# A change to a kernel

A Trainium2 kernel in Tile. Each change is traced through the code before it is run; then its result is given, and at the end why.

## The inputs

From the reference program:

~~~python
D_MODEL = 1024
BATCH = 1
SEQ = 256
DEPTH = 2
D_FF = 2816
FFN_RESIDUAL = 0.5
SSD_HEADS = 16
SSD_HEAD_DIM = 64
D_SSM = SSD_HEADS * SSD_HEAD_DIM
SSD_GROUPS = 2
D_STATE = 128
CONV_WIDTH = 4
CHUNK = 128
CONV_CH = D_SSM + 2 * SSD_GROUPS * D_STATE
POOL_WINDOWS = (2, 4, 8, 16)
POOL_GROUP = 256
D_POOL = POOL_GROUP * len(POOL_WINDOWS)
IN_PROJ = D_SSM + CONV_CH + SSD_HEADS + D_POOL
D_MIX_EVEN = D_SSM + D_POOL
ATTN_HEADS = 16
ATTN_KV_HEADS = 4
ATTN_GROUP = ATTN_HEADS // ATTN_KV_HEADS
ATTN_HEAD_DIM = 64
WINDOW = 128
BLOCK = 128
QKV_DIM = (ATTN_HEADS + 2 * ATTN_KV_HEADS) * ATTN_HEAD_DIM
MEM_LEN = 256
MEM_HEADS = 4
MEM_HEAD_DIM = D_MODEL // MEM_HEADS
EPS = 1e-6
N_EVEN = (DEPTH + 1) // 2
N_ODD = DEPTH // 2
kernel_name = "hybrid_ssd_pool_swa_macaron_trunk"
~~~

The reference program's inputs, by name, type and shape:

~~~text
x: float32 [1, 256, 1024]
mem: float32 [1, 256, 1024]
mem_norm: float32 [1024]
mem_wkv: float32 [1024, 2048]
mem_knorm: float32 [256]
ffn1_norm: float32 [2, 1024]
ffn1_wi: float32 [2, 1024, 5632]
ffn1_wo: float32 [2, 2816, 1024]
mix_norm: float32 [2, 1024]
ssd_in_proj: float32 [1, 1024, 3600]
ssd_conv_w: float32 [1, 4, 1536]
ssd_conv_b: float32 [1, 1536]
ssd_dt_bias: float32 [1, 16]
ssd_a_log: float32 [1, 16]
ssd_d: float32 [1, 16]
ssd_norm: float32 [1, 1024]
pool_w: float32 [1, 4, 256, 256]
pool_scale: float32 [1, 1024]
even_out_proj: float32 [1, 2048, 1024]
attn_wqkv: float32 [1, 1024, 1536]
attn_bqkv: float32 [1, 1536]
attn_qnorm: float32 [1, 64]
attn_knorm: float32 [1, 64]
attn_sinks: float32 [1, 16]
attn_wo: float32 [1, 1024, 1024]
attn_bo: float32 [1, 1024]
xattn_norm: float32 [2, 1024]
xattn_wq: float32 [2, 1024, 1024]
xattn_qnorm: float32 [2, 256]
xattn_wo: float32 [2, 1024, 1024]
ffn2_norm: float32 [2, 1024]
ffn2_wi: float32 [2, 1024, 5632]
ffn2_wo: float32 [2, 2816, 1024]
~~~

## The kernel

This version passes the check below. Parts that the changes do not touch are left out, as marked.

~~~python
import math
from contextlib import ExitStack
import concourse.bass as bass
import concourse.tile as tile
from concourse import mybir
from concourse._compat import with_exitstack
F32 = mybir.dt.float32
F32R = mybir.dt.float32r
I32 = mybir.dt.int32
AF = mybir.ActivationFunctionType
ALU = mybir.AluOpType
AX = mybir.AxisListType
PSUM = bass.MemoryType.PSUM
P = 128
D = 1024
NT = 256
KT = 8
DFF = 2816
NFF = 22
# ... lines 20 to 25 stand in the diff
    i = np.arange(P)
    c[:, C_TRI:C_TRI + P] = i[:, None] <= i[None, :]
    dist = i[:, None] + P - np.arange(2 * P)[None, :]
# ... lines 29 to 35 left out
class Trunk:
    def __init__(self, ctx, tc, a):
# ... lines 38 to 43 left out
        self.sp = pool("small", 2)
        self.mm = pool("mm", 4, space=PSUM)
        self.aux = pool("aux", 4, space=PSUM)
    def bank(self, name="mmb"):
        return self.mm.tile([P, 512], F32, tag="mm", name=name)
    def abank(self, name="auxb"):
        return self.aux.tile([P, 512], F32, tag="aux", name=name)
# ... lines 51 to 69 left out
    def plan(self, src, ka, cols, step, perm=None, halves=None):
        self.chunks.append((src, ka, cols, step, perm, halves))
    def start_chunk(self):
# ... lines 73 to 75 left out
        if halves is None:
# ... lines 77 to 83 left out
        def get(k, c, n=P):
            hi, lo = units[k // step]
            return hi[:, k % step, c:c + n], lo[:, k % step, c:c + n]
        self.ready.append(get)
    def take(self):
        while self.started < min(self.taken + 2, len(self.chunks)):
# ... lines 90 to 104 stand in the diff
        self.in_task = True
        due = sorted((t for t in self.tasks if which(t[0])), key=lambda t: t[0])
        self.tasks = [t for t in self.tasks if not which(t[0])]
        for _, fn in due:
            fn()
        self.in_task = False
    def flush(self):
        while self.tasks:
            first = min(t[0] for t in self.tasks)
            self.run_tasks(lambda due: due == first)
    def mm3(self, ps, w, x, start, stop, then=None):
        mm = self.nc.tensor.matmul
        (wh, wl), (xh, xl) = w, x
        mm(ps, lhsT=wh, rhs=xh, start=start, stop=False, skip_group_check=True)
        mm(ps, lhsT=wh, rhs=xl, start=False, stop=False, skip_group_check=True)
        mm(ps, lhsT=wl, rhs=xh, start=False, stop=stop, skip_group_check=True)
        if then:
            then()
# ... lines 123 to 125 left out
    def project(self, groups, late=False, then=None):
        for ks in ((range(6), range(6, 8)) if late else (range(8),)):
            for ps, get, c, first in groups:
                for k in ks:
                    self.mm3(ps, get(k, c), self.hk(k), first and k == 0, k == 7,
                             then if k == 7 and ps is groups[-1][0] else None)
    def rsqrt(self, v, n, y=None):
        nc = self.nc
        if y is None:
            y = self.sp.tile([P, n], F32, tag=f"rsy{n}", name="rsy")
        t = self.sp.tile([P, n], F32, tag=f"rst{n}", name="rst")
# ... lines 137 to 139 left out
                                scalar2=0x5F375A86, op0=ALU.mult, op1=ALU.add)
        for _ in range(3):
            nc.vector.tensor_tensor(out=t, in0=y, in1=y, op=ALU.mult)
# ... lines 143 to 149 stand in the diff
        dg = self.sp.tile([P, 2, P], F32, tag="diag", name="diag", bufs=1) if wide else None
        def sums():
            ps = self.abank("stat")
            for b in range(2):
                nc.tensor.matmul(ps[:, b:b + 1], lhsT=acc[:, b * P:(b + 1) * P], rhs=self.ones[:, 0:1],
                                 start=True, stop=True)
            v = self.sp.tile([P, 2], F32, tag="var", name="var")
            nc.vector.tensor_scalar(out=v, in0=ps[:, 0:2], scalar1=1.0 / n, scalar2=EPS,
                                    op0=ALU.mult, op1=ALU.add)
            self.rsqrt(v, 2, r)
            if wide:
# ... lines 161 to 167 stand in the diff
            bc = self.abank("rbc")
            for b in range(2):
                nc.tensor.matmul(bc[:, b * P:(b + 1) * P], lhsT=self.ones, rhs=dg[:, b, :],
                                 start=True, stop=True)
# ... lines 172 to 178 stand in the diff
        if first:
            nc.scalar.activation(acc, src, AF.Square)
            return
        sq = self.sp.tile([P, NT], F32, tag="sq", name="sq")
        nc.scalar.activation(sq, src, AF.Square)
        nc.vector.tensor_tensor(out=acc, in0=acc, in1=sq, op=ALU.add)
    def x_ready(self, m, gain):
        nc = self.nc
        if gain is None:
            return
        xm = self.x[:, m, :]
        if m == 0:
            self.acc = self.sp.tile([P, NT], F32, tag="acc", name="acc")
        if gain[2]:
            self.square_into(self.acc, xm, m == 0)
            if m == KT - 1:
                self.normalised(gain)
            return
        g = self.col(gain[0], 8 * gain[1] + m)
        nc.scalar.activation(self.h_hi[:, m, :], xm, AF.Identity, scale=g)
        nc.vector.scalar_tensor_tensor(out=self.h_lo[:, m, :], in0=xm, scalar=g,
# ... lines 200 to 206 stand in the diff
            for m in range(KT):
                t = self.sp.tile([P, NT], F32, tag="xn", name="xn")
                nc.vector.scalar_tensor_tensor(out=t, in0=self.x[:, m, :],
                                               scalar=self.col(gain[0], 8 * gain[1] + m), in1=rb,
                                               op0=ALU.mult, op1=ALU.mult)
                nc.scalar.copy(self.h_hi[:, m, :], t)
                nc.vector.tensor_tensor(out=self.h_lo[:, m, :], in0=t, in1=self.h_hi[:, m, :].bitcast(F32),
                                        op=ALU.subtract)
        _, rb = self.rstd(self.acc, D, self.sp, "rbx", then=scale)
    def setup(self):
# ... lines 217 to 219 left out
        xn = self.rawp.tile([P, 2, D], F32, tag="raw", name="xn")
# ... lines 221 to 268 left out
    def turn(self, cols, rows, n):
        ps = self.abank("colT")
        self.nc.tensor.transpose(ps[:, :n], rows[:n, :], self.idn[:n, :n])
        self.nc.vector.tensor_copy(cols, ps[:, :n])
# ... lines 273 to 275 left out
    def first_input(self, xn):
        nc = self.nc
        banks = []
        for q in range(4):
            ps = self.abank("xT")
            banks.append(ps)
# ... lines 282 to 286 left out
            for t in range(2):
# ... lines 288 to 290 left out
                nc.vector.scalar_tensor_tensor(out=self.h_lo[:, m, :], in0=src, scalar=g,
                                               in1=self.h_hi[:, m, :].bitcast(F32),
                                               op0=ALU.mult, op1=ALU.subtract)
        self.start_chunk()
        self.start_chunk()
        acc = self.sp.tile([P, NT], F32, tag="acc", name="acc")
        for q in range(4):
# ... lines 298 to 304 stand in the diff
            self.plan(wi[:, DFF + j * 256:DFF + (j + 1) * 256], KT, 256, 4)
        if last:
            for c in range(2):
                for k0 in range(0, NFF, 4):
                    kn = min(4, NFF - k0)
                    self.plan(wo[k0 * P:(k0 + kn) * P, c * 512:(c + 1) * 512], kn, 512, 2)
            return
        for mp in range(4):
            for k0, kn in ((0, 8), (8, 8), (16, 6)):
                self.plan(wo[k0 * P:(k0 + kn) * P, mp * 256:(mp + 1) * 256], kn, 256, 4)
    def ffn(self, gain, early=None):
        nc = self.nc
        with ExitStack() as es:
            ap = es.enter_context(self.tc.tile_pool(name="ffn", bufs=1, reuse_waits="tile"))
# ... lines 319 to 324 stand in the diff
                grp = [[(banks[t][:, :NT], g, t * P, True), (banks[t][:, NT:], u, t * P, False)]
                       for t in range(2)]
                if j == 0:
                    self.project(grp[0] + grp[1], late=True)
# ... lines 329 to 344 stand in the diff
                if j == 4 and early:
                    early()
            if gain is None:
                return self.ffn_last(a_hi, a_lo, tp)
            for mp in range(4):
                banks = [self.bank(), self.bank()]
                for k0, kn in ((0, 8), (8, 8), (16, 6)):
                    w = self.take()
                    for u in range(0, kn, 4):
                        for t in range(2):
                            for k in range(u, min(u + 4, kn)):
                                f = k0 + k
                                self.mm3(banks[t][:, :NT], w(k, t * P), (a_hi[:, f, :], a_lo[:, f, :]),
                                         f == 0, f == NFF - 1)
                for t in range(2):
                    m = 2 * mp + t
                    nc.vector.scalar_tensor_tensor(out=self.x[:, m, :], in0=banks[t][:, :NT], scalar=0.5,
                                                   in1=self.x[:, m, :], op0=ALU.mult, op1=ALU.add)
                    self.x_ready(m, gain)
    def ffn_last(self, a_hi, a_lo, tp):
        nc = self.nc
        xn = tp.tile([P, 2, D], F32, tag="xn", name="xn", bufs=1)
        def turn(b, q):
            ps = self.abank("xN")
            for m in range(4):
                nc.tensor.transpose(ps[:, m * P:(m + 1) * P],
# ... lines 371 to 377 stand in the diff
                kn = min(4, NFF - k0)
                w = self.take()
                for u in range(0, kn, 2):
                    for b in range(2):
                        for k in range(u, u + 2):
# ... lines 383 to 385 left out
                            for i, (l, r) in enumerate(((a_hi, wh), (a_lo, wh), (a_hi, wl))):
                                nc.tensor.matmul(banks[b], lhsT=l[:, f, tok], rhs=r,
                                                 start=f == 0 and i == 0, stop=f == NFF - 1 and i == 2)
                            self.tick(2)
            for b in range(2):
                o = tp.tile([P, 512], F32, tag="o", name="o")
                nc.vector.scalar_tensor_tensor(out=o, in0=banks[b], scalar=0.5,
                                               in1=xn[:, b, c * 512:(c + 1) * 512], op0=ALU.mult, op1=ALU.add)
                nc.sync.dma_start(out=self.a["out"][0, b * P:(b + 1) * P, c * 512:(c + 1) * 512], in_=o)
    def mixer(self, gain):
        nc, a = self.nc, self.a
        with ExitStack() as es:
            ap = es.enter_context(self.tc.tile_pool(name="mix", bufs=1, reuse_waits="tile"))
            tp = es.enter_context(self.tc.tile_pool(name="mixt", bufs=2, reuse_waits="tile"))
            hs = es.enter_context(ExitStack())
            hp = hs.enter_context(self.tc.tile_pool(name="heads", bufs=1, reuse_waits="tile"))
# ... lines 402 to 430 left out
            bank = lambda: self.bank()[:, :NT]
            d16 = sml("d16", [16, NT])
            st = {}
            def steps():
                st["v"] = self.steps(d16, dtb, expa, sml)
            def decays():
                st["acs"] = self.decays(st["v"][1], sml)
            def cbt():
# ... lines 439 to 447 left out
            def turn(j):
                ps = self.abank("xsN")
                for t in range(2):
                    for c in range(2):
                        nc.tensor.transpose(ps[:, c * 256 + t * P:c * 256 + (t + 1) * P],
                                            y[:, 2 * j + t, c * P:(c + 1) * P], self.idn)
                nc.scalar.copy(xsn[:, :, 256 * j:256 * j + 256], ps.rearrange("p (c n) -> p c n", c=2))
            def decay(j):
                dt = st["v"][0]
                acs, off, at_hi, at_lo = st["acs"]
                for h in (2 * j, 2 * j + 1):
# ... lines 459 to 474 left out
                    st["m", h] = m
            def heads(j):
                ps = self.abank("yps")
                for h in (2 * j, 2 * j + 1):
                    m = st.pop(("m", h))
                    o = ps[64 * (h % 2):64 * (h % 2) + 64, :]
                    nc.tensor.matmul(o[:, :NT], lhsT=xsn[:, 0, h * 64:h * 64 + 64], rhs=m[:, :NT],
                                     start=True, stop=False)
                    nc.tensor.matmul(o[:, P:NT], lhsT=xsn[:, 1, h * 64:h * 64 + 64], rhs=m[:, NT:],
                                     start=False, stop=True)
                nc.vector.scalar_tensor_tensor(out=y[:, j, :], in0=y[:, j, :], scalar=dcol[:, j:j + 1],
                                               in1=ps[:, :NT], op0=ALU.mult, op1=ALU.add)
            def pooled(k, p_hi, p_lo):
                for t in range(2):
                    ps = self.abank("pool")[:, :NT]
                    for q in range(2):
                        w = wpool(2 * k + q, t * P)
# ... lines 492 to 505 stand in the diff
            for ct in range(12):
                if ct % 2 == 0:
                    w = self.take()
                ps = bank()
                self.project([(ps, w, ct % 2 * P, True)])
                conv(ps, ct - 4 if ct >= 4 else ct + 8, y[:, ct - 4, :] if ct >= 4 else bc[:, ct, :])
            wpool = self.take()
            for k in range(4):
                win = 2 << k
                w = self.take()
                p_hi = tp.tile([P, 2, NT], F32R, tag="p_hi", name="p_hi")
                p_lo = tp.tile([P, 2, NT], F32R, tag="p_lo", name="p_lo")
                for t in range(2):
                    ps = bank()
                    self.project([(ps, w, t * P, True)])
                    u = tp.tile([P, NT + 16], F32, tag="pu", name="pu")
                    nc.gpsimd.memset(u[:, :16], 0.0)
                    nc.scalar.copy(u[:, 16:], ps)
                    cur, lo = u, 0
                    for lv in range(k + 1):
                        s = 1 << lv
                        nxt = tp.tile([P, NT + 16], F32, tag=f"pw{lv % 2}", name="pw")
# ... lines 528 to 532 left out
                                            in1=self.cnt[:, k, :win], op=ALU.mult)
                    nc.vector.scalar_tensor_tensor(out=u[:, 16:], in0=cur[:, 16:], scalar=1.0 / win,
                                                   in1=u[:, 16:], op0=ALU.mult, op1=ALU.subtract)
# ... lines 536 to 542 stand in the diff
                                                   scalar=self.col("ssd_norm", f), in1=rb,
                                                   op0=ALU.mult, op1=ALU.mult)
                    nc.scalar.copy(y_hi[:, f, :], y[:, f, :])
                    nc.vector.tensor_tensor(out=y_lo[:, f, :], in0=y[:, f, :], in1=y_hi[:, f, :].bitcast(F32),
                                            op=ALU.subtract)
            rbg = []
            for f in range(8):
# ... lines 550 to 553 left out
                if f % 2 == 0:
                    w = self.take()
                ps = bank()
                self.project([(ps, w, f % 2 * P, True)])
                z = tp.tile([P, NT], F32, tag="z", name="z", bufs=3)
                nc.scalar.activation(z, ps, AF.Silu)
                nc.vector.tensor_tensor(out=y[:, f, :], in0=y[:, f, :], in1=z, op=ALU.mult)
                if f % 4 == 0:
# ... lines 562 to 568 stand in the diff
                self.k_outer(banks, self.take(), [(k, f0 + k) for k in range(2)],
                             lambda f: (p_hi8[:, f, :], p_lo8[:, f, :]), f0 == 0)
            for mt in range(4):
                w = self.take()
                for u in (0, 4):
                    for t in range(2):
                        for k in range(u, u + 4):
                            self.mm3(banks[mt][:, t * NT:(t + 1) * NT], w(k, t * P),
                                     (y_hi[:, k, :], y_lo[:, k, :]), False, k == 7)
                self.add_pair(banks[mt], mt, gain)
    def plan_mixer(self, w_in, pool_w, w_out):
        self.plan(w_in[:, 2560:2688], KT, P, 8)
        cols = [2048, 2304] + [1024 + 256 * j for j in range(4)]
        for c in cols:
            self.plan(w_in[:, c:c + 256], KT, 256, 4)
        self.plan(pool_w.rearrange("g k c -> (g k) c"), 8, 256, 4)
        for c in [2576 + 256 * j for j in range(4)] + [256 * j for j in range(4)]:
            self.plan(w_in[:, c:c + 256], KT, 256, 4)
        for f0 in range(0, 8, 2):
# ... lines 588 to 590 left out
    def k_outer(self, banks, w, ks, kk, first):
        for k, f in ks:
            for m in range(KT):
                self.mm3(banks[m // 2][:, (m % 2) * NT:(m % 2 + 1) * NT], w(k, m * P), kk(f),
                         first and k == 0 and m % 2 == 0, False)
    def add_pair(self, bank, mp, gain, bias=None):
# ... lines 597 to 606 left out
    def steps(self, d16, dtb, expa, sml):
        nc = self.nc
        ps = self.abank("dtT")
# ... lines 610 to 629 left out
    def decays(self, adt, sml):
        nc, V = self.nc, self.nc.vector
        ps = self.abank("acs")
# ... lines 633 to 645 left out
    def put(self, hi, lo, ps, g):
        nc = self.nc
        nc.scalar.activation(hi, ps, AF.Identity, scale=g)
        nc.vector.scalar_tensor_tensor(out=lo, in0=ps, scalar=g, in1=hi.bitcast(F32),
                                       op0=ALU.mult, op1=ALU.subtract)
    def memory_input(self, mp):
        nc = self.nc
        raw = mp.tile([P, 2, D], F32, name="mraw")
        nc.sync.dma_start(out=raw, in_=self.a["mem"].rearrange("o (b p) d -> p (o b) d", p=P))
        self.t_hi, self.t_lo = (mp.tile([P, KT, NT], F32R, name=n) for n in ("t_hi", "t_lo"))
        sq = mp.tile([P, D], F32, name="msq")
# ... lines 657 to 659 left out
        nc.vector.tensor_scalar(out=ss, in0=ss, scalar1=1.0 / D, scalar2=EPS, op0=ALU.mult, op1=ALU.add)
# ... lines 661 to 664 left out
        def turn(m):
            ps = self.abank("memT")
            for b in range(2):
# ... lines 668 to 674 stand in the diff
                self.plan(wkv[k0 * P:(k0 + 4) * P, c * 512:(c + 1) * 512], 4, 512, 2)
    def memory_split(self, kp):
        nc = self.nc
        self.mk_hi, self.mk_lo = (kp.tile([P, 8, NT], F32R, name=n) for n in ("mk_hi", "mk_lo"))
        self.mv_hi, self.mv_lo = (kp.tile([P, 2, D], F32R, name=n) for n in ("mv_hi", "mv_lo"))
        for src, hi, lo in ((self.mk, self.mk_hi, self.mk_lo), (self.mv, self.mv_hi, self.mv_lo)):
            n = src.shape[1] // 2
            for q in (slice(0, n), slice(n, 2 * n)):
                nc.scalar.copy(hi[:, q, :], src[:, q, :])
                nc.vector.tensor_tensor(out=lo[:, q, :], in0=src[:, q, :], in1=hi[:, q, :].bitcast(F32),
                                        op=ALU.subtract)
    def memory(self, kp):
# ... lines 687 to 689 left out
        self.mv = kp.tile([P, 2, D], F32, name="mv")
        with ExitStack() as es:
            tp = es.enter_context(self.tc.tile_pool(name="memt", bufs=2, reuse_waits="tile"))
            for c in range(4):
                banks = [self.bank(), self.bank()]
# ... lines 695 to 704 left out
                ks = tp.tile([P, 4], F32, tag="ks", name="ks")
                junk = tp.tile([P, 256], F32, tag="junk", name="junk")
                for b in range(2):
                    for h in range(2):
                        nc.scalar.activation(junk, banks[b][:, h * 256:(h + 1) * 256], AF.Square,
# ... lines 710 to 712 left out
                kn = tp.tile([P, 2, 512], F32, tag="kn", name="kn")
                for b in range(2):
                    for h in range(2):
                        nc.vector.tensor_scalar(out=kn[:, b, h * 256:(h + 1) * 256],
                                                in0=banks[b][:, h * 256:(h + 1) * 256],
                                                scalar1=rk[:, 2 * b + h:2 * b + h + 1], scalar2=None, op0=ALU.mult)
                def turn(c, kn):
                    for q in range(4):
                        ps = self.abank("kT")
                        for b in range(2):
                            nc.tensor.transpose(ps[:, b * P:(b + 1) * P], kn[:, b, q * P:(q + 1) * P], self.idn)
# ... lines 724 to 730 stand in the diff
            f = k0 + k
            wh, wl = w(k, 0, 512)
            for i, (l, r) in enumerate(((t_hi, wh), (t_lo, wh), (t_hi, wl))):
# ... lines 734 to 736 left out
    def xattn(self, layer, gain):
        nc, a = self.nc, self.a
        with ExitStack() as es:
            ap = es.enter_context(self.tc.tile_pool(name="xat", bufs=1, reuse_waits="tile"))
            tp = es.enter_context(self.tc.tile_pool(name="xatt", bufs=2, reuse_waits="tile"))
# ... lines 742 to 744 left out
            st = {}
            def query(hd, bank):
                if hd == 0:
                    nc.vector.scalar_tensor_tensor(out=r2, in0=self.R, scalar=1.0 / 256, in1=self.R,
                                                   op0=ALU.mult, op1=ALU.mult)
                    nc.vector.tensor_scalar(out=r16, in0=self.R, scalar1=1.0 / 16, scalar2=None, op0=ALU.mult)
                q_hi, q_lo = (tp.tile([P, 2, NT], F32R, tag=n, name=n) for n in ("q_hi", "q_lo"))
                sq = tp.tile([P, 2, NT], F32, tag="qsq", name="qsq")
                for e in range(2):
                    self.put(q_hi[:, e, :], q_lo[:, e, :], bank[:, e * NT:(e + 1) * NT],
                             self.col("xattn_qnorm", 2 * layer + e))
                nc.scalar.activation(sq, bank.rearrange("p (e n) -> p e n", e=2), AF.Square)
                nc.vector.tensor_tensor(out=sq[:, 0, :], in0=sq[:, 0, :], in1=sq[:, 1, :], op=ALU.add)
                st["q", hd] = q_hi, q_lo, sq
            def scores(hd):
# ... lines 760 to 790 left out
            def turn(hd):
                p = st.pop(("p", hd))
                pt = self.abank("pT")
                for b in range(2):
                    for kb in range(2):
                        nc.tensor.transpose(pt[:, kb * NT + b * P:kb * NT + (b + 1) * P],
                                            p[:, b, kb * P:(kb + 1) * P], self.idn)
                p_hi, p_lo = (tp.tile([P, 2, NT], F32R, tag=n, name=n) for n in ("xp_hi", "xp_lo"))
                pt3 = pt.rearrange("p (k n) -> p k n", k=2)
                nc.scalar.copy(p_hi, pt3)
                nc.vector.tensor_tensor(out=p_lo, in0=pt3, in1=p_hi.bitcast(F32), op=ALU.subtract)
                st["pt", hd] = p_hi, p_lo
            def output(hd):
                p_hi, p_lo = st.pop(("pt", hd))
                o = self.abank("oT")
                for e in range(2):
                    cc = slice(hd * 256 + e * P, hd * 256 + (e + 1) * P)
                    for kb in range(2):
                        self.mm3(o[:, e * NT:(e + 1) * NT], (self.mv_hi[:, kb, cc], self.mv_lo[:, kb, cc]),
                                 (p_hi[:, kb, :], p_lo[:, kb, :]), e == 0 and kb == 0, kb == 1)
                o3 = o.rearrange("p (e n) -> p e n", e=2)
# ... lines 812 to 838 stand in the diff
        for f0 in (0, 2):
            self.plan(wo[f0 * P:(f0 + 2) * P, :], 2, D, 1)
        for c in range(2):
            self.plan(wo[4 * P:, c * 512:(c + 1) * 512], 4, 512, 2)
    def last_rows(self, banks, kk, gain, bias=None):
        for c in range(2):
            w = self.take()
            for u in (0, 2):
                for m in range(4):
                    for k in (u, u + 1):
                        self.mm3(banks[2 * c + m // 2][:, m % 2 * NT:(m % 2 + 1) * NT], w(k, m * P),
                                 kk(4 + k), False, k == 3)
                    if u == 2 and m % 2 == 1:
                        self.add_pair(banks[2 * c + m // 2], 2 * c + m // 2, gain, bias)
    def attention(self, gain):
        nc, a = self.nc, self.a
        with ExitStack() as es:
            ap = es.enter_context(self.tc.tile_pool(name="att", bufs=1, reuse_waits="tile"))
            tp = es.enter_context(self.tc.tile_pool(name="attt", bufs=2, reuse_waits="tile"))
# ... lines 858 to 873 left out
            kn = ap.tile([P, 2, NT], F32, name="kn")
            kt = ap.tile([P, 2, NT], F32, name="kt")
            st = {}
            def turn_keys():
                ps = self.abank("kT")
                for c in range(2):
                    for b in range(2):
                        nc.tensor.transpose(ps[:, c * NT + b * P:c * NT + (b + 1) * P],
                                            kn[:, b, c * P:(c + 1) * P], self.idn)
                nc.scalar.activation(kt, ps.rearrange("p (c n) -> p c n", c=2), AF.Identity, scale=gg)
            def keys_values():
                ss = ap.tile([P, 8], F32, name="ss")
                for b in range(2):
                    kv = tp.tile([P, 512], F32, tag="kv", name="kv")
                    nc.vector.scalar_tensor_tensor(out=kv, in0=banks[b], scalar=self.R[:, b:b + 1], in1=bkv,
                                                   op0=ALU.mult, op1=ALU.add)
                    nc.scalar.copy(kn[:, b, :], kv[:, :256])
                    nc.scalar.copy(vn[:, b, :], kv[:, 256:])
                    sq = tp.tile([P, 256], F32, tag="ksq", name="ksq", bufs=1)
                    nc.scalar.activation(sq, kv[:, :256], AF.Square)
                    nc.vector.tensor_reduce(out=ss[:, 4 * b:4 * b + 4],
                                            in_=sq.rearrange("p (h d) -> p h d", d=64), axis=AX.X, op=ALU.add)
                nc.vector.tensor_scalar(out=ss, in0=ss, scalar1=1.0 / 64, scalar2=EPS, op0=ALU.mult, op1=ALU.add)
                rk = self.rsqrt(ss, 8)
                for b in range(2):
# ... lines 899 to 905 stand in the diff
                qt = st["qt", c]
                nc.vector.tensor_tensor(out=qt[:, i, :], in0=bank, in1=self.RB, op=ALU.mult)
                nc.scalar.activation(qt[:, i, :], qt[:, i, :], AF.Identity, bias=self.col("bq", 4 * c + i))
                sq = tp.tile([P, NT], F32, tag="asq", name="asq", bufs=3)
                nc.scalar.activation(sq, qt[:, i, :], AF.Square)
                st["sq", c, i] = sq
            def query_norm(c, i):
                sq = st.pop(("sq", c, i))
                if i % 2 == 0:
                    st["qs", c, i // 2] = tp.tile([P, 2, 4], F32, tag="qs", name="qs")
                qs = st["qs", c, i // 2]
                ps = self.abank("qst")
                for b in range(2):
                    nc.tensor.matmul(ps[:, 2 * b:2 * b + 2], lhsT=sq[:, b * P:(b + 1) * P], rhs=self.blk,
                                     start=True, stop=True)
                nc.vector.tensor_scalar(out=qs[:, :, 2 * (i % 2):2 * (i % 2) + 2],
                                        in0=ps[:, :4].rearrange("p (b h) -> p b h", b=2), scalar1=1.0 / 64,
                                        scalar2=EPS, op0=ALU.mult, op1=ALU.add)
                if i % 2 == 1:
                    rq = self.rsqrt(qs.rearrange("p b n -> p (b n)"), 8)
                    nc.vector.tensor_scalar(out=rq, in0=rq, scalar1=0.125, scalar2=None, op0=ALU.mult)
                    st["rq", c, i // 2] = rq
            def scores(c, g):
# ... lines 929 to 961 left out
                st["s", c, g] = s
            def turn(c, g, n):
                s = st["s", c, g]
                pt = self.abank("pT")
                for q in range(3):
                    nc.tensor.transpose(pt[:, q * P:(q + 1) * P], s[:, n, q * P:(q + 1) * P], self.idn)
                p = tp.tile([P, 384], F32, tag="pT", name="pT", bufs=3)
                nc.scalar.copy(p, pt[:, :384])
                st["p", c, g, n] = p
            def output(c, g, n):
                p, hf = st.pop(("p", c, g, n)), n % 2
                if hf == 0:
                    st["o"] = self.abank("oT")
                o = st["o"]
                vc = slice((2 * c + hf) * 64, (2 * c + hf) * 64 + 64)
                oh = o[64 * hf:64 * hf + 64, :]
                nc.tensor.matmul(oh[:, :NT], lhsT=vn[:, 0, vc], rhs=p[:, :NT], start=True, stop=False)
                nc.tensor.matmul(oh[:, P:NT], lhsT=vn[:, 1, vc], rhs=p[:, NT:], start=False, stop=True)
                if hf == 1:
                    f = 4 * c + 2 * g + n // 2
# ... lines 982 to 993 stand in the diff
            for ks in ((0, 4), (4, 6), (6, 8)):
# ... lines 995 to 1022 stand in the diff
        perm = lambda r: r.rearrange("p (h i d) -> p i h d", h=2, i=4)
        for c in range(2):
            for q in range(2):
                self.plan(wqkv[q * 512:(q + 1) * 512, c * 512:(c + 1) * 512], 4, 512, 2, perm)
        for i0 in (0, 2):
            self.plan(wo, 2, D, 1, None, [(4 * hf + i0) * 64 for hf in range(2)])
        for c in range(2):
            self.plan(wo[:, c * 512:(c + 1) * 512], 4, 512, 2, None, [(8 + 4 * hf) * 64 for hf in range(2)])
# ... lines 1031 to 1037 stand in the diff
        self.plan_mixer(a["ssd_in_proj"][0], a["pool_w"][0], a["even_out_proj"][0])
        self.plan_xattn(a["xattn_wq"][0], a["xattn_wo"][0])
        self.plan_ffn(a["ffn2_wi"][0], a["ffn2_wo"][0])
# ... lines 1041 to 1046 left out
    def blocks(self):
        self.setup()
        g = lambda n, l=0, pre=False: (n, l, pre)
        with ExitStack() as kv:
            with self.tc.tile_pool(name="memf", bufs=1, reuse_waits="tile") as fp:
                with self.tc.tile_pool(name="memin", bufs=1, reuse_waits="tile") as mp:
                    self.ffn(g("mix_norm", 0, True), lambda: self.memory_input(mp))
                    self.memory(fp)
                self.mixer(g("xattn_norm"))
# ... lines 1056 to 1080 left out
    data = {n: _np.ascontiguousarray(inputs[n]) for n in _INS}
# ... lines 1082 to 1092 left out
~~~

## The check

Each version is built for the chip and then run in the instruction-level simulator with its race detector on. The run must end, and the outputs must be finite and agree with the reference within bounds. A version can fail by a data race, a semaphore race, a deadlock, NaN or inf, wrong values, a read of memory that it has not written, or a refusal by the build. The simulator fills memory that was never written with NaN and refuses most reads of bytes that still belong to an earlier tile. Tile gives a tile its slot at its first write; tiles of one tag take their slots in the order in which the code first writes them, while other ready work may be reordered; a deadlock over slots is found when the kernel is built. The race detector takes semaphore waits and drains, with what follows from them, as order. Queue order serves between TensorE's matmuls and transposes, except in the row-tile case below; on another engine it does not order a compute instruction's write after an earlier compute instruction's read, whatever the distance. It also counts as data races, when nothing orders them, two engines on one PSUM bank and 32-partition quadrant, reads included; two matmuls from different row tiles of one tiling mode into one bank and quadrant; and two Pool instructions in which different Q7 cores both read or both write the same 16 partitions, the cores being counted from each operand's start partition. A wait on an engine's compute instruction covers its earlier compute instructions. Most reads of SBUF or PSUM bytes last written under another tensor's name are refused, padding included.

## Change 1, to the kernel above

~~~diff
--- before.py
+++ after.py
@@ -20,6 +20,20 @@
 EPS = 1e-6
 SLOPES = [2.0 ** (-8.0 * (h + 1) / 16) for h in range(16)]
 FAR = 1e32
+LAGS = {
+    "sums": 4, "spread": 8, "first_sums": 10, "first_spread": 14,
+    "memT": 16, "kT": 9,
+    "steps": 4, "decays": 14, "cbt": 16, "pool": 5, "group_sums": 6, "group_spread": 10,
+    "last": 2, "keys": 7,
+    "xsT": [19 + 4 * j for j in range(4)],
+    "decay": [20 + 4 * j for j in range(8)],
+    "heads": [24 + 4 * j for j in range(8)],
+    "x_scores": [10, 11, 14, 18], "x_turn": [14, 15, 18, 22], "x_out": [16, 18, 22, 24],
+    "qnorm": [11 + 2 * i for i in range(8)],
+    "a_scores": [14, 18, 22, 26],
+    "a_turn": [18, 19, 20, 21, 22, 23, 24, 25, 26, 27, 28, 29, 28, 29, 30, 31],
+    "a_out": [20, 21, 22, 23, 24, 25, 26, 27, 28, 29, 30, 31, 30, 31, 32, 32],
+}
 C_TRI, C_DIST, C_CNT, C_BLK, C_END = 0, 128, 384, 448, 450
 def constant_columns(np):
     c = np.zeros((P, C_END), np.float32)
@@ -90,15 +104,16 @@
             self.start_chunk()
         self.taken += 1
         return self.ready[self.taken - 1]
-    def defer(self, lag, fn):
-        self.tasks.append((self.now + lag, fn))
+    def defer(self, key, fn, i=None, plus=0):
+        lag = LAGS[key] if i is None else LAGS[key][i]
+        self.tasks.append((self.now + lag + plus, fn))
     def tick(self, n=1):
         if self.in_task:
             return
         self.count += n
-        if self.count < 8:
+        if self.count < 4:
             return
-        self.count -= 8
+        self.count -= 4
         self.now += 1
         self.run_tasks(lambda due: due <= self.now)
     def run_tasks(self, which):
@@ -143,7 +158,7 @@
             nc.vector.scalar_tensor_tensor(out=t, in0=t, scalar=-0.5, in1=v, op0=ALU.mult, op1=ALU.mult)
             nc.vector.scalar_tensor_tensor(out=y, in0=t, scalar=1.5, in1=y, op0=ALU.add, op1=ALU.mult)
         return y
-    def rstd(self, acc, n, pool, tag, lags=(2, 4), then=None, wide=True):
+    def rstd(self, acc, n, pool, tag, name='', then=None, wide=True):
         nc = self.nc
         r = self.sp.tile([P, 2], F32, tag="rcol", name="rcol")
         rb = pool.tile([P, NT], F32, tag=tag, name="rb", bufs=2) if wide else None
@@ -161,7 +176,7 @@
                 for b in range(2):
                     nc.vector.tensor_scalar(out=dg[:, b, :], in0=self.idn, scalar1=r[:, b:b + 1],
                                             scalar2=None, op0=ALU.mult)
-                self.defer(lags[1] - lags[0], spread)
+                self.defer(name + 'spread', spread, plus=-LAGS[name + 'sums'])
             elif then:
                 then()
         def spread():
@@ -172,7 +187,7 @@
             nc.scalar.copy(rb, bc[:, :NT])
             if then:
                 then()
-        self.defer(lags[0], sums)
+        self.defer(name + 'sums', sums)
         return r, rb
     def square_into(self, acc, src, first):
         nc = self.nc
@@ -200,7 +215,19 @@
                                        in1=self.h_hi[:, m, :].bitcast(F32), op0=ALU.mult, op1=ALU.subtract)
         self.square_into(self.acc, xm, m == 0)
         if m == KT - 1:
-            self.R, self.RB = self.rstd(self.acc, D, self.sp, "rbx", wide=gain[0] != "xattn_norm")
+            self.block_rstd(self.acc, wide=gain[0] != "xattn_norm")
+    def block_rstd(self, acc, name="", wide=True):
+        self.waiting = []
+        def done():
+            fns, self.waiting = self.waiting, None
+            for fn in fns:
+                fn()
+        self.R, self.RB = self.rstd(acc, D, self.sp, "rbx", name, done, wide)
+    def normed(self, fn):
+        if self.waiting is None:
+            fn()
+        else:
+            self.waiting.append(fn)
     def normalised(self, gain):
         nc = self.nc
         def scale():
@@ -298,7 +325,7 @@
             nc.vector.tensor_copy(self.x[:, 2 * q:2 * q + 2, :], banks[q].rearrange("p (t n) -> p t n", t=2))
         for m in range(KT):
             self.square_into(acc, self.x[:, m, :], m == 0)
-        self.R, self.RB = self.rstd(acc, D, self.sp, "rbx", lags=(3, 4))
+        self.block_rstd(acc, "first_")
     def plan_ffn(self, wi, wo, last=False):
         for j in range(NFF // 2):
             self.plan(wi[:, j * 256:(j + 1) * 256], KT, 256, 4)
@@ -319,6 +346,16 @@
             tp = es.enter_context(self.tc.tile_pool(name="ffnt", bufs=2, reuse_waits="tile"))
             a_hi = ap.tile([P, NFF, NT], F32R, name="a_hi")
             a_lo = ap.tile([P, NFF, NT], F32R, name="a_lo")
+            def evac(f, bank):
+                gu = tp.tile([P, 2, NT], F32, tag="gu", name="gu")
+                nc.vector.tensor_tensor(out=gu, in0=bank.rearrange("p (a n) -> p a n", a=2),
+                                        in1=self.RB[:, None, :].to_broadcast([P, 2, NT]), op=ALU.mult)
+                s = tp.tile([P, NT], F32, tag="s", name="s")
+                nc.scalar.activation(s, gu[:, 0, :], AF.Silu)
+                nc.vector.tensor_tensor(out=s, in0=s, in1=gu[:, 1, :], op=ALU.mult)
+                nc.scalar.copy(a_hi[:, f, :], s)
+                nc.vector.tensor_tensor(out=a_lo[:, f, :], in0=s, in1=a_hi[:, f, :].bitcast(F32),
+                                        op=ALU.subtract)
             for j in range(NFF // 2):
                 g, u = self.take(), self.take()
                 banks = [self.bank(), self.bank()]
@@ -329,16 +366,7 @@
                 for t in range(2):
                     if j:
                         self.project(grp[t])
-                    f = 2 * j + t
-                    gu = tp.tile([P, 2, NT], F32, tag="gu", name="gu")
-                    nc.vector.tensor_tensor(out=gu, in0=banks[t].rearrange("p (a n) -> p a n", a=2),
-                                            in1=self.RB[:, None, :].to_broadcast([P, 2, NT]), op=ALU.mult)
-                    s = tp.tile([P, NT], F32, tag="s", name="s")
-                    nc.scalar.activation(s, gu[:, 0, :], AF.Silu)
-                    nc.vector.tensor_tensor(out=s, in0=s, in1=gu[:, 1, :], op=ALU.mult)
-                    nc.scalar.copy(a_hi[:, f, :], s)
-                    nc.vector.tensor_tensor(out=a_lo[:, f, :], in0=s, in1=a_hi[:, f, :].bitcast(F32),
-                                            op=ALU.subtract)
+                    self.normed(lambda f=2 * j + t, bank=banks[t]: evac(f, bank))
                 if j == 2:
                     while self.late_cols:
                         self.turn(*self.late_cols.pop())
@@ -371,7 +399,7 @@
                                     self.x[:, q * 4 + m, b * P:(b + 1) * P], self.idn)
             nc.scalar.copy(xn[:, b, q * 512:(q + 1) * 512], ps)
         for i in range(4):
-            self.defer(i + 1, lambda i=i: turn(i % 2, i // 2))
+            self.defer('last', lambda i=i: turn(i % 2, i // 2), plus=2 * i)
         for c in range(2):
             banks = [self.bank(), self.bank()]
             for k0 in range(0, NFF, 4):
@@ -492,14 +520,14 @@
                         self.mm3(ps, w, (p_hi[:, q, :], p_lo[:, q, :]), q == 0, q == 1)
                     f = 2 * k + t
                     self.put(p_hi8[:, f, :], p_lo8[:, f, :], ps, self.col("pool_scale", f))
-            self.defer(2, steps)
-            self.defer(4, decays)
-            self.defer(8, cbt)
+            self.defer("steps", steps)
+            self.defer("decays", decays)
+            self.defer("cbt", cbt)
             for j in range(4):
-                self.defer(9 + 2 * j, lambda j=j: turn(j))
+                self.defer("xsT", lambda j=j: turn(j), j)
             for j in range(8):
-                self.defer(10 + 2 * j, lambda j=j: decay(j))
-                self.defer(12 + 2 * j, lambda j=j: heads(j))
+                self.defer("decay", lambda j=j: decay(j), j)
+                self.defer("heads", lambda j=j: heads(j), j)
             w, ps = self.take(), bank()
             self.project([(ps, w, 0, True)])
             nc.scalar.copy(d16, ps[:16])
@@ -536,7 +564,7 @@
                     nc.scalar.copy(p_hi[:, t, :], u[:, 16:])
                     nc.vector.tensor_tensor(out=p_lo[:, t, :], in0=u[:, 16:], in1=p_hi[:, t, :].bitcast(F32),
                                             op=ALU.subtract)
-                self.defer(2, lambda k=k, h=p_hi, l=p_lo: pooled(k, h, l))
+                self.defer('pool', lambda k=k, h=p_hi, l=p_lo: pooled(k, h, l))
             def norm(f0, f1, rb):
                 for f in range(f0, f1):
                     nc.vector.scalar_tensor_tensor(out=y[:, f, :], in0=y[:, f, :],
@@ -562,7 +590,7 @@
                     gacc = tp.tile([P, NT], F32, tag="gacc", name="gacc")
                 self.square_into(gacc, y[:, f, :], f % 4 == 0)
                 if f % 4 == 3:
-                    rbg.append(self.rstd(gacc, 512, tp, "rbg", lags=(2, 3),
+                    rbg.append(self.rstd(gacc, 512, tp, "rbg", "group_",
                                          then=lambda f=f: norm(f - 3, f + 1, rbg[f // 4]))[1])
             banks = [self.bank() for _ in range(4)]
             for f0 in range(0, 8, 2):
@@ -668,7 +696,7 @@
                 nc.tensor.transpose(ps[:, b * P:(b + 1) * P], raw[:, b, m * P:(m + 1) * P], self.idn)
             self.put(self.t_hi[:, m, :], self.t_lo[:, m, :], ps[:, :NT], self.col("mem_norm", m))
         for m in range(KT):
-            self.defer(8 + m, lambda m=m: turn(m))
+            self.defer('memT', lambda m=m: turn(m), plus=2 * m)
     def plan_memory(self, wkv):
         for c in range(4):
             for k0 in (0, 4):
@@ -724,7 +752,7 @@
                         f = 4 * c + q
                         nc.scalar.activation(self.mk[:, f, :], ps[:, :NT], AF.Identity,
                                              scale=self.col("mem_knorm", f % 2))
-                self.defer(2, lambda c=c, kn=kn: turn(c, kn))
+                self.defer('kT', lambda c=c, kn=kn: turn(c, kn))
     def token_mm(self, ps, w, ks, k0, t_hi, t_lo, b):
         tok = slice(b * P, (b + 1) * P)
         for k in range(*ks):
@@ -812,27 +840,24 @@
                 oh, ol = k_hi[:, 2 * hd:2 * hd + 2, :], k_lo[:, 2 * hd:2 * hd + 2, :]
                 nc.scalar.copy(oh, o3)
                 nc.vector.tensor_tensor(out=ol, in0=o3, in1=oh.bitcast(F32), op=ALU.subtract)
-            plan = {5: [(scores, 0)], 6: [(scores, 1)], 7: [(turn, 0)], 8: [(output, 0), (scores, 2)],
-                    9: [(turn, 1), (scores, 3)], 10: [(output, 1), (turn, 2)], 11: [(output, 2), (turn, 3)],
-                    12: [(output, 3)]}
-            for lag, fns in plan.items():
-                for fn, hd in fns:
-                    self.defer(lag, lambda fn=fn, hd=hd: fn(hd))
+            for hd in range(4):
+                for key, fn in (("x_scores", scores), ("x_turn", turn), ("x_out", output)):
+                    self.defer(key, lambda fn=fn, hd=hd: fn(hd), hd)
             banks, grp = [], []
             for hd in range(2):
                 w = self.take()
                 banks.append(self.bank())
                 grp += [(banks[hd][:, :NT], w, 0, True), (banks[hd][:, NT:], w, P, False)]
-            self.project(grp, True, lambda: [query(hd, banks[hd]) for hd in range(2)])
+            self.project(grp, True, lambda: [self.normed(lambda hd=hd: query(hd, banks[hd])) for hd in range(2)])
             for hd in (2, 3):
                 w, bank = self.take(), self.bank()
                 self.project([(bank[:, :NT], w, 0, True), (bank[:, NT:], w, P, False)],
-                             False, lambda: query(hd, bank))
-            banks = [self.bank() for _ in range(4)]
+                             False, lambda hd=hd, bank=bank: self.normed(lambda: query(hd, bank)))
+            wide = [self.bank() for _ in range(4)]
             kk = lambda f: (k_hi[:, f, :], k_lo[:, f, :])
             for f0 in (0, 2):
-                self.k_outer(banks, self.take(), [(k, f0 + k) for k in range(2)], kk, f0 == 0)
-            self.last_rows(banks, kk, gain)
+                self.k_outer(wide, self.take(), [(k, f0 + k) for k in range(2)], kk, f0 == 0)
+            self.last_rows(wide, kk, gain)
     def plan_xattn(self, wq, wo):
         for hd in range(4):
             self.plan(wq[:, hd * 256:(hd + 1) * 256], KT, 256, 4)
@@ -899,7 +924,7 @@
                     k3 = kn[:, b, :].rearrange("p (h d) -> p h d", d=64)
                     nc.vector.tensor_tensor(out=k3, in0=k3,
                                             in1=rk[:, 4 * b:4 * b + 4, None].to_broadcast([P, 4, 64]), op=ALU.mult)
-                self.defer(3, turn_keys)
+                self.defer('keys', turn_keys)
             def query(c, i, bank):
                 if i == 0:
                     st["qt", c] = tp.tile([P, 4, NT], F32, tag="qt", name="qt")
@@ -982,12 +1007,6 @@
                     nc.scalar.copy(k_hi[:, f, :], o[:, :NT])
                     nc.vector.tensor_tensor(out=k_lo[:, f, :], in0=o[:, :NT], in1=k_hi[:, f, :].bitcast(F32),
                                             op=ALU.subtract)
-            def outputs(c, g):
-                for n in range(5):
-                    if n < 4:
-                        turn(c, g, n)
-                    if n:
-                        output(c, g, n - 1)
             blocks = ((0, 0, P), (1, P, 384))
             wk = [self.take(), self.take()]
             banks = [self.bank(), self.bank()]
@@ -995,28 +1014,27 @@
                 for b in range(2):
                     q = ks[0] // 4
                     self.token_mm(banks[b], wk[q], (ks[0] - 4 * q, ks[1] - 4 * q), 4 * q, self.h_hi, self.h_lo, b)
-            keys_values()
+            self.normed(keys_values)
             for c in range(2):
                 for i in range(4):
-                    self.defer(4 * c + i + 2, lambda c=c, i=i: query_norm(c, i))
-            plan = {5: (scores, 0, 0), 6: (scores, 0, 1), 8: (outputs, 0, 0), 9: (scores, 1, 0),
-                    10: (outputs, 0, 1), 11: (scores, 1, 1)}
-            for lag, (fn, c, g) in plan.items():
-                self.defer(lag, lambda fn=fn, c=c, g=g: fn(c, g))
+                    self.defer("qnorm", lambda c=c, i=i: query_norm(c, i), 4 * c + i)
+                for g in range(2):
+                    self.defer("a_scores", lambda c=c, g=g: scores(c, g), 2 * c + g)
+                    for n in range(4):
+                        self.defer("a_turn", lambda c=c, g=g, n=n: turn(c, g, n), 8 * c + 4 * g + n)
+                        self.defer("a_out", lambda c=c, g=g, n=n: output(c, g, n), 8 * c + 4 * g + n)
             for c in range(2):
                 w = [self.take(), self.take()]
                 get = lambda k, col: w[k // 4](k % 4, col)
                 for i in range(4):
                     ps = self.bank()[:, :NT]
-                    self.project([(ps, get, i * P, True)], False, lambda: query(c, i, ps))
-            banks = [self.bank() for _ in range(4)]
+                    self.project([(ps, get, i * P, True)], False, lambda c=c, i=i, ps=ps: self.normed(lambda: query(c, i, ps)))
+            wide = [self.bank() for _ in range(4)]
             kk = lambda f: (k_hi[:, f, :], k_lo[:, f, :])
             for i0 in (0, 2):
-                self.k_outer(banks, self.take(), [(k, i0 + k) for k in range(2)], kk, i0 == 0)
+                self.k_outer(wide, self.take(), [(k, i0 + k) for k in range(2)], kk, i0 == 0)
             self.flush()
-            outputs(1, 0)
-            outputs(1, 1)
-            self.last_rows(banks, kk, gain, "attn_bo")
+            self.last_rows(wide, kk, gain, "attn_bo")
     def plan_attention(self, wqkv, wo):
         for q in range(2):
             self.plan(wqkv[q * 512:(q + 1) * 512, 1024:1536], 4, 512, 2)
@@ -1031,7 +1049,7 @@
     def run(self):
         a = self.a
         self.chunks, self.ready, self.started, self.taken = [], [], 0, 0
-        self.tasks, self.now, self.count, self.in_task = [], 0, 0, False
+        self.tasks, self.now, self.count, self.in_task, self.waiting = [], 0, 0, False, None
         self.other_side = "right" if self.tc.default_side == "left" else "left"
         self.plan_ffn(a["ffn1_wi"][0], a["ffn1_wo"][0])
         self.plan_memory(a["mem_wkv"])
~~~

### Trace

1. The diff in order.
 - `LAGS`: a table of delays, in units of `now`.
 - `defer`: takes a key, an index and `plus`. `tick`: threshold 8 becomes 4.
 - `rstd`: keys replace `lags`. `spread` is deferred by its lag minus the `sums` lag.
 - `block_rstd`/`normed`: the list `self.waiting` holds closures that read `self.R`/`self.RB`.
 - `first_input`: `first_` keys.
 - `ffn`: `evac(f, bank)` goes through `normed`; tags `gu`, `s`; banks of tag `mm`.
 - `ffn_last`, mixer, pool, group norm, `memT`, `kT`: keyed lags.
 - `xattn`: keyed lags, `normed` queries, four output banks renamed `wide`.
 - `attention`: `outputs` removed; `turn` and `output` are deferred one by one; `keys_values` and queries go through `normed`; `wide` again.
 - `run`: `waiting` starts as `None`.

2. Unit of time. The line that ticks inside `mm3` is left out. `ffn_last` ticks 2 for three matmuls of 512 columns, so one per `mm3` of 256 columns is the natural reading, giving four `mm3` per step of `now`. Old lags doubled keep the old points: `cbt` 8 to 16, `decay` 10+2j to 20+4j, `heads` 12+2j to 24+4j. The deferred order by `now` does not depend on this reading.

3. Can `evac` hold banks too long at the first FFN? Tag `mm` has 4 slots. `j=0` uses two banks and 4*8 = 32 `mm3`, so `now` is +8. `j=1` takes two more, 16 `mm3` each, reaching +12 and +16. `first_sums` runs at +10 and `first_spread` at +14, inside the second half of `j=1`. `done` then evacuates the waiting banks before `j=2` first writes a fifth. The last closure finds `waiting` None and runs at once. Closed by `fns, self.waiting = self.waiting, None`.

4. Does a closure see a wrong `R` or bank? `self.R, self.RB` is assigned when `rstd` returns, while `done` runs later. For `xattn_norm`, `wide` is false and `elif then: then()` calls `done` after `rsqrt`; `query` there reads only `R`. Defaults such as `bank=banks[t]` and `c=c, i=i, ps=ps` fix the loop values, and `wide` no longer rebinds the `banks` that `keys_values` closes over.

5. xattn order. Queries 0 and 1 come at 32 `mm3`, query 2 at 48, query 3 at 64. `scores` are due at 10, 11, 14, 18, or 40, 44, 56, 72 `mm3`, each after its query. Output 0 is due at 16, which the 64th `mm3` reaches; `k_outer` reads `kk(0)` and `kk(1)` next. Output 1 at 18 (72) precedes `kk(2)` at 80. Output 2 at 22 (88) precedes `last_rows` at 96, and output 3 at 24 (96) precedes `kk(6)`. At 18 the stable sort gives output 1, turn 2, scores 3; of the two slots of `xp_hi`, output 0 at 16 frees one before turn 2.

6. Pool and group lags. `pooled(k)` is due 20 `mm3` after its deferral. `p_hi` of k+2 is written after 16 plus 8, so two slots serve. Group 0 spreads at +10 and group 1 sums at 8+6 = +14, so the single `diag` slot is free. `kT` at 9 comes after the next `kn` at about 8 and before the third column chunk ends.

7. Attention, tag `asq`, `bufs=3`. Query i is written at step 2(i+1); `query_norm` i is due at 11+2i. Queries 0 to 4 therefore precede `query_norm(0)` in code, five squares for three slots. Is there a cycle? The fourth square waits for the matmuls of `query_norm(0)`, which read only square 0 and `self.blk` and write an aux bank. By their operands they need neither square 3 nor anything after it. No cycle appears in the printed lines.

8. Norm before scores: `query_norm` 1, 3, 5, 7 are due at 13, 17, 21, 25, and `scores` at 14, 18, 22, 26. The key `st["rq", c, i // 2]` fits `g`. The inside of `scores` is left out.

9. Outputs. With index `8 * c + 4 * g + n`, `a_out` gives: (0,0) 20 to 23; (0,1) 24 to 27; (1,0) 28, 29, 30, 31; (1,1) 30, 31, 32, 32. The last two groups overlap. `output` keeps its bank in one shared entry: `if hf == 0: st["o"] = self.abank("oT")`, then `o = st["o"]`. Can a pair be split?

10. The tasks at 30 and 31 run in `flush`. The queries take 64 `mm3` and `k_outer` 32, so `now` is only about +24 before it. `flush` takes each smallest due value, and `sorted` keeps insertion order on ties.
 - Due 30: `output(1,0,2)` has `hf=0`, opens bank A and writes partitions 0-63. Then `output(1,1,0)`, also `hf=0`, opens bank B, replaces `st["o"]`, and writes B's partitions 0-63.
 - Due 31: `output(1,0,3)` has `hf=1`, takes B, and writes partitions 64-127. With f = 4+0+1 = 5 it copies all of B into `k_hi[:, 5, :]` and subtracts it into `k_lo`.
 - Then `output(1,1,1)` overwrites B's partitions 64-127 and copies B to f = 6, which is right.

11. Consequence: chunk 5 has the head of (1,1,0) in its lower 64 rows where (1,0,2) belongs. A is never read. B's partitions 0-63 are fully written by (1,1,0), so the data is finite and owned, and the dependencies on B are tracked. The removed `outputs(c, g)` ran each pair whole. `last_rows` reads `kk(5)` and adds the projection into `x`, so 64 of 1024 attention channels are another head's for every token.

12. Slots there: at 29 a fourth `pT` tile appears for three slots. Its copy waits for `output(1,0,2)`, which needs its own `p` and an aux bank; `turn(1,1,1)` holds only one of four. No cycle.

13. Weighing: the slot pressure in steps 7 and 12 is a possible build trouble without a shown cycle. The mix of banks in step 10 is fixed by the list order on every schedule. The forecast is a finished run with finite outputs that disagree with the reference.

Verdict before the run: it gives wrong values (chance of passing: 4 in 100).

### Result

The version read memory that it had not written, or went out of bounds.

~~~text
RuntimeError: Attempt to read data for sbuf tensor ao_hi_10243 (id: 1153) accessed memory that's potentially conflicting with
  - a_hi_8052 (line 347, id: 924)
~~~

## Trying a fix

A read of `ao_hi_10243` met bytes still owned by `a_hi_8052`, the tile named at line 347. `ao_hi` is likely attention's `k_hi`, whose allocation is left out. Counting one tick per `mm3`, eight queries of 8 advance `now` by 16, so `k_outer` reads chunks 0, 1, 2, 3 from +16, +18, +20, +22. `a_out` writes them at 21, 23, 25, 27. The reads are therefore traced before their writes, and no dependency can hold them. The changed `LAGS` set this off; the doubled old lags gave 16 and 20. Outputs must precede each chunk's read, with norms and scores earlier still. Retuning the table keeps deferred interleaving; an earlier `flush` would bunch it. Step 10's split through `st["o"]` is a second fault, cured by a key per group.

~~~diff
--- before.py
+++ after.py
@@ -30,8 +30,8 @@
     "heads": [24 + 4 * j for j in range(8)],
     "x_scores": [10, 11, 14, 18], "x_turn": [14, 15, 18, 22], "x_out": [16, 18, 22, 24],
-    "qnorm": [11 + 2 * i for i in range(8)],
-    "a_scores": [14, 18, 22, 26],
-    "a_turn": [18, 19, 20, 21, 22, 23, 24, 25, 26, 27, 28, 29, 28, 29, 30, 31],
-    "a_out": [20, 21, 22, 23, 24, 25, 26, 27, 28, 29, 30, 31, 30, 31, 32, 32],
+    "qnorm": [4 + 2 * i for i in range(8)],
+    "a_scores": [10, 12, 18, 22],
+    "a_turn": [12 + i for i in range(16)],
+    "a_out": [13 + i for i in range(16)],
 }
 C_TRI, C_DIST, C_CNT, C_BLK, C_END = 0, 128, 384, 448, 450
@@ -997,6 +997,6 @@
                 p, hf = st.pop(("p", c, g, n)), n % 2
                 if hf == 0:
-                    st["o"] = self.abank("oT")
-                o = st["o"]
+                    st["o", c, g] = self.abank("oT")
+                o = st["o", c, g]
                 vc = slice((2 * c + hf) * 64, (2 * c + hf) * 64 + 64)
                 oh = o[64 * hf:64 * hf + 64, :]
~~~

Chunks 0 to 3 are now written at 14, 16, 18 and 20, before their reads at 16, 18, 20 and 22; `flush` finishes chunks 4 to 7. Norms and scores return to twice their old lags, after `turn_keys` at 7, and each turn precedes its output by one step. Pairs no longer overlap and own their banks. The risk is the left-out tick and the body of `scores`, or a later fault that the stopped run hid. Chance of passing: 84 in 100.

The patched version passed the check.

The run confirms that the two edits together pass; the patched version was not run on a chip. The retimed lags cure the read before its write, and attention stays deferred in single tasks. What goes is the later lags that the change gave attention's norms, scores, turns and outputs, one step between each turn and its output except the last pair, whose gap was already one, and the overlap of the last two groups. By the same count two phrases of the try are wrong. `flush` finishes only chunks 6 and 7, since chunks 4 and 5 are written at 22 and 24, within `k_outer`. Only the scores all come after `turn_keys` at 7; the first two norms are due at 4 and 6. The `st["o", c, g]` hunk was not tested alone. The tick and `k_hi`'s declaration remain readings of left-out lines.

## Why change 1 failed

Tile orders a read only after writes that stand before it in the code, and a deferred task stands where `tick` or `flush` runs it. A slice whose write is due after its consumer, with no `flush` before the read, therefore has no producer at the read.

Before the change, `(outputs, 0, 0)` at lag 8 and `(outputs, 0, 1)` at lag 10 stood just ahead of the `k_outer` reads that needed them.

A chip would be harmed: TensorE would multiply leftover bytes. The printed lags and loops show this, given the reading of the left-out tick line.

The trace in hindsight. Steps 9 and 10 stopped short: what they say of the overlap and of `now` is true, but a comparison is missing. The forecast in step 13, a finished run with finite outputs, is false. Step 10 states that "The queries take 64 `mm3` and `k_outer` 32, so `now` is only about +24 before it", yet never sets the reads inside that span against the `a_out` lags of the first two groups. Step 5 made exactly this comparison for `x_out`. `self.k_outer(wide, self.take(), [(k, i0 + k) for k in range(2)], kk, i0 == 0)` beside the `a_out` table showed the fault.

Step 2 checked only lags that doubled. The attention lags did not: `query_norm` went from `4 * c + i + 2`, doubled 4 + 2i, to 11 + 2i.

The shared `st["o"]` of step 10 is a real second fault by the code, but the unwritten read stopped the run first, so its wrong values were not run. The patched version removes it twice over: its pairs no longer overlap, and `st["o", c, g]` gives each group its own entry.

To carry over. When deferred work gets new lags, convert every consumer's place in the code to the same time unit and check that each slice's write runs ahead of its first read in the code, by its lag or by a `flush` before the read, for each block separately.
